# A change to a kernel

A Trainium2 kernel in raw Bass. Each change is traced through the code before it is run; then its result is given, and at the end why.

## The inputs

From the reference program:

~~~python
D_MODEL = 1024
BATCH = 1
SEQ = 1024
DEPTH = 1
CHUNK = 64
D_MIX = D_MODEL
SB_HEADS = 8
SB_HEAD_DIM = 64
D_SB = SB_HEADS * SB_HEAD_DIM
CONV_GROUPS = 8
D_CONV = D_MIX - D_SB
CONV_WIDTH = 3
Q_BLOCK = 128
D_IN_PROJ = 3 * D_SB + 3 * D_CONV
PEER_HEADS = 8
N_KEYS = 128
N_EXPERTS = N_KEYS * N_KEYS
D_KEY = 256
D_HALF = D_KEY // 2
TOPK_HALF = 16
TOPK = 16
TOKEN_BLOCK = 128
EPS = 1e-6
kernel_name = "hymba_stickbreak_shortconv_peer_block"
_drawn_inputs = setup_inputs
def setup_inputs(seed: int = 0) -> dict:
    key = jax.random.key(seed)
    ks = jax.random.split(key, 16)
    f32 = jnp.float32
    def gain(k, n):
        return (1.0 + 0.02 * jax.random.normal(k, (DEPTH, n))).astype(f32)
    return {
        "x": jax.random.normal(ks[0], (BATCH, SEQ, D_MODEL), f32),
        "norm1_g": gain(ks[1], D_MODEL),
        "w_in": jax.random.normal(ks[2], (DEPTH, D_MODEL, D_IN_PROJ), f32) * D_MODEL ** -0.5,
        "q_norm_g": gain(ks[3], SB_HEAD_DIM),
        "k_norm_g": gain(ks[4], SB_HEAD_DIM),
        "conv_w": jax.random.normal(ks[5], (DEPTH, CONV_WIDTH, D_CONV), f32) * CONV_WIDTH ** -0.5,
        "sb_out_g": gain(ks[6], D_SB),
        "conv_out_g": gain(ks[7], D_CONV),
        "w_out": jax.random.normal(ks[8], (DEPTH, D_MIX, D_MODEL), f32) * D_MIX ** -0.5,
        "norm2_g": gain(ks[9], D_MODEL),
        "peer_w_q": jax.random.normal(ks[10], (DEPTH, D_MODEL, PEER_HEADS * D_KEY), f32) * D_MODEL ** -0.5,
        "peer_sub_keys": jax.random.normal(ks[11], (DEPTH, 2, N_KEYS, D_HALF), f32) * D_HALF ** -0.5,
        "peer_u": jax.random.normal(ks[12], (DEPTH, N_EXPERTS, D_MODEL), f32) * D_MODEL ** -0.5,
        "peer_v": jax.random.normal(ks[13], (DEPTH, N_EXPERTS, D_MODEL), f32) * 0.5,
    }
def setup_inputs(seed=0):
    import zlib
    import numpy as np
    out = dict(_drawn_inputs(seed))
    spreads = {}
    factors = {'q_norm_g': 11.161,
     'k_norm_g': 15.521,
     'conv_out_g': 2.81,
     'sb_out_g': 5.178,
     'norm2_g': 3.55}
    for name, (base, spread) in spreads.items():
        noise = np.random.default_rng([zlib.crc32(name.encode()), seed]).standard_normal(out[name].shape)
        drawn = base * np.exp(spread * noise) if base else spread * noise
        out[name] = __import__('jax').numpy.asarray(drawn.astype(out[name].dtype))
    for name, factor in factors.items():
        out[name] = (out[name] * factor).astype(out[name].dtype)
    return out
~~~

## The kernel

This version passes the check below. Parts that the changes do not touch are left out, as marked.

~~~python
from contextlib import ExitStack
import concourse.bass as bass
from concourse import mybir
F32 = mybir.dt.float32
U32 = mybir.dt.uint32
I32 = mybir.dt.int32
ALU = mybir.AluOpType
ACT = mybir.ActivationFunctionType
AX_X = mybir.AxisListType.X
P = 128
D = 1024
S = 1024
BLOCKS = S // P
KD = D // P
HEADS = 8
DH = 64
DSB = HEADS * DH
CH = DSB // P
SCALE = DH ** -0.5
PH = 8
TOPK = 16
NKEYS = 128
PICKS = PH * TOPK
HALF = P // 2
PAIRS = PICKS // 2
QUARTERS = 4
QPICKS = PICKS // QUARTERS
SLOTS = 8
U_HOLD, V_HOLD = 5, SLOTS
TURN = U_HOLD + V_HOLD
CELLS = TURN + 1
W_SLOTS = 3
X_SLOTS = 3
H_SLOTS = 2
G_SLOTS = 4
S_SLOTS = 7
MIX_LAG = 3
PIECES = 48
HELD = 11
EARLY = 32
SPARE = 5
TURN_OVER = SPARE + W_SLOTS
X_AT = (28, 30)
SPARE_END = 4 * TURN_OVER - W_SLOTS
FIRST_HELD = PIECES - HELD
FIRST_ROOM = FIRST_HELD - 6
LOAD_FROM = 8
WARM = 22
EPS = 1e-6
MASKED = -1e30
TAKEN = -3e38
MAGIC = float(0x5F3759DF)
SUPER = (1, 1, 2, 2, 2)
FIRST = [sum(SUPER[:f]) for f in range(len(SUPER))]
REST_BEGIN = 3
WHEN = [(-1, -1, 16), (8, 66, 84), (72, 224, 262), (262, 470, 514), (521, 732, 775)]
RANK_TIME = [0, 2, 4, 7, 9, 11, 14, 15, 17, 20, 25]
RANK_LEAD = 34
RANK_BEGIN = 2
STORE_LATER, LOAD_LATER = 6, 10
X_LATE = 4
H2_AT = {3: 266, 5: 518, 7: 790}
PIECE_K, PIECE_V, PIECE_CONV, PIECE_OUT, PIECE_PEER = 4, 8, 12, 24, 32
EARLY_PICKS, FIRST_GATES, FIRST_PICKS = PIECE_PEER + 5, PIECE_PEER + 8, PIECE_PEER + 10
SOON = TOPK // 2
C_G1, C_CONV, C_GCV, C_GSB, C_GQ, C_GK, C_G2, C_END = 0, 8, 20, 24, 28, 29, 30, 38
def super_of(b):
    return max(f for f in range(len(SUPER)) if FIRST[f] <= b)
def heads_at_once(b):
    return max(1, min(HEADS, S // (P * (b + 1)) // 2 * 2))
def passes(b):
    return HEADS // heads_at_once(b)
PASS0 = [sum(passes(b) for b in range(b0)) for b0 in range(BLOCKS + 1)]
def cell(t):
    return -t * pow(U_HOLD, -1, TURN) % TURN
def home(f, j):
    if j >= FIRST_HELD:
        return "held", j - FIRST_HELD
    if f == 0:
        return ("early", j % CELLS) if j < EARLY else ("stream", 0)
    if f == 1 and j < SPARE_END and j % TURN_OVER < SPARE:
        return "spare", j % TURN_OVER
    if j >= FIRST_ROOM:
        kind, room = divmod(j - FIRST_ROOM, 3)
        if f <= room + 1:
            return ("vals", "keys")[kind], room + 1
    return "stream", 0
STREAM = [(f, j) for f in range(len(SUPER)) for j in range(PIECES) if home(f, j)[0] == "stream"]
PLACED = ([(0, j) for j in range(FIRST_HELD, PIECES)] + [(1, j) for j in range(SPARE)]
          + [(1, j) for j in range(FIRST_ROOM, FIRST_HELD)])
def piece_at(n, j):
    if n == 2 and PIECE_OUT <= j < PIECE_PEER:
        return PIECE_OUT + (0, 1, 4, 5, 2, 3, 6, 7)[j - PIECE_OUT]
    return j
def front_steps(f):
    n, blocks = SUPER[f], range(FIRST[f], FIRST[f] + SUPER[f])
    piece = (2.8, 2.0)[n - 1] * n
    def w(*pieces):
        if n == 1:
            return [(piece, ("w", j)) for j in pieces]
        return [(piece / 2, (half, j)) for j in pieces for half in ("v", "w")]
    def pause(ticks):
        return 0.0, ("pause", ticks)
    main = [(1.0, ("norm", blocks[0]))]
    for b in blocks[1:]:
        main += [pause(X_LATE if b >= X_SLOTS + 2 else 0), (1.0, ("norm", b))]
    main += [pause(1), (6.0, ("root1", blocks[0])), pause(6)]
    main += [(2.0, ("h_scale", b)) for b in blocks] + [pause(2)]
    main += [(3.0, ("h", b)) for b in blocks] + [(3.0, ("hT", b)) for b in blocks] + [pause(4)]
    main += w(*range(PIECE_V)) + [(1.0, ("qk_square", b)) for b in blocks] + w(8)
    main += [(6.0, ("qk_root", blocks[0]))] + w(9, 10) + [(3.0, ("qk_scale", b)) for b in blocks] + w(11)
    conv = []
    for c in range(CH):
        j = PIECE_CONV + 3 * c
        if n == 2 and c == 0:
            conv += w(j, j + 1) + [(3.0, ("qk_turn", blocks[0]))] + w(j + 2)
            conv += [(2.0 * n, ("conv", c)), (3.0, ("qk_turn", blocks[1]))]
        else:
            conv += w(*range(j, j + 3)) + [(2.0 * n, ("conv", c))]
    turns = [(b, p) for b in blocks for p in range(passes(b))]
    if n == 1:
        main += [pause(2), (3.0, ("qk_turn", blocks[0]))]
        attend = []
        for b, p in turns:
            attend += [(4.0, ("scores", b, p)), (6.0, ("stick", b, p)), (3.0, ("turn", b, p)),
                       (2.0, ("values", b, p))]
        attend += [(2.0, ("sb_turn", blocks[0])), (1.0, ("sb_sum", blocks[0])), (4.0, ("root2", blocks[0]))]
        main += conv[:3] + attend[:1] + conv[3:5] + attend[1:2] + conv[5:] + attend[2:3] + [(2.0, ("conv_sum",))]
        rest = attend[3:]
        a = 6 if f else 4
        main += rest[:-a]
        main += w(24) if f == 0 else []
        for step, j in zip(rest[-a:], range(25 if f == 0 else 24, 28)):
            main += [step] + w(j)
        main += rest[len(rest) - a + (4 if f else 3):]
        main += [(1.5, ("add", 1, 0)), (1.5, ("add", 1, 1))]
        main += w(*range(28, 32)) + [(1.5, ("add", 0, 0)), (1.5, ("add", 0, 1))]
    else:
        main += conv[:-3] + [(4.0, ("scores", *turns[0]))] + conv[-3:]
        for s in range(len(turns) + 3):
            if s >= 3:
                b, p = turns[s - 3]
                main += [(2.0, ("values", b, p))]
            if 2 <= s < len(turns) + 2:
                main += [(3.0, ("turn", *turns[s - 2]))]
            if s >= 3 and p == passes(b) - 1:
                main += [(2.0, ("sb_turn", b))]
            if 0 < s < len(turns):
                main += [(4.0, ("scores", *turns[s]))]
            if 1 <= s < len(turns) + 1:
                main += [(6.0, ("stick", *turns[s - 1]))]
            if s == 1:
                main += [(2.0, ("conv_sum",))]
            if s >= 3 and p == passes(b) - 1:
                main += [(1.0, ("sb_sum", b))]
        main += [(4.0, ("root2", blocks[0]))]
        for half in range(2):
            for part in (1, 0):
                j = 24 + 4 * half + 2 * (1 - part)
                main += w(j, j + 1) + [(1.5 * n, ("add", part, half))]
    main += [pause(2 if n == 2 else 0)] + [(4.0, ("x_turn", b)) for b in blocks]
    main += [(2.0 if n == 2 else 0.0, ("g2", blocks[0]))] if f else []
    main += [(1.0, ("h2_square", b)) for b in blocks]
    main += [(4.0, ("h2_root", blocks[0])), (2.0, ("h2", blocks[0]))]
    main += [(0.0, ("h2_copy", blocks[0]))] if f else []
    lag, peers = (1 if f == 0 else 2), []
    for j in range(PIECES - PIECE_PEER + lag):
        if j < PIECES - PIECE_PEER:
            peers += w(PIECE_PEER + j)
        if f == 0 and j % 4 == 0 and j:
            peers.insert(len(peers) - 1, (0.5, ("part", j - lag)))
            peers.insert(len(peers) - 1, (1.0, ("key_scores", j // 4 - 1)))
        elif f == 0 and j == 2:
            peers.insert(len(peers) - 1, (0.5, ("part", j - lag)))
            peers.insert(len(peers) - 1, (0.0, ("key_scores_half",)))
        elif j >= lag:
            peers += [(0.5, ("part", j - lag))]
            if (j - lag) % 4 == 3:
                peers += [(1.0, ("key_scores", (j - lag) // 4))]
    if f:
        split = 1 + max(k for k, (_, step) in enumerate(peers) if step == ("key_scores", 0))
        return main + peers[:split], peers[split:]
    place = {step: 1 + k for k, (_, step) in enumerate(peers)}
    head, e, g, z = (place[step] for step in (("key_scores", 0), ("w", EARLY_PICKS), ("w", FIRST_GATES), ("w", FIRST_PICKS)))
    once = [(1.0, (name, *part)) for name, *part in (
        ("first_rank", 0), ("first_rank", 1), ("first_turn",), ("later_rank",), ("later_sums",), ("gate", 0, 0), ("later_look",),
        ("turn_picks", 0, 0))]
    return (main + peers[:head] + [(0.0, ("h2_copy", 0))] + once[:2] + peers[head:e] + once[2:5] + peers[e:g] + once[5:6]
            + peers[g:z] + once[6:]), peers[z:]
def rank_steps(b, q):
    names = [("rank", 0), ("rank", 1), ("rank", 2), ("combine", 0), ("combine", 1), ("combine", 2), ("gate",),
             ("look_up", 0), ("look_up", 1), ("look_up", 2), ("turn_picks",)]
    return [(1.0, (name, b, q, *part)) for name, *part in names]
VECTOR_RANK = {"rank": 1.9, "combine": 1.9, "look_up": 1.8}
VECTOR_SPARE = 1.2
def vector_load(out):
    busy, over = {}, 0.0
    for tick in range(BLOCKS * PICKS):
        for f, name, *args in out.get(tick, ()):
            n = SUPER[f]
            if name == "stick":
                over += 3.6 * heads_at_once(args[0]) * P * (args[0] + 1) / S
            over += {"root1": 2.4, "hT": 1.4, "qk_root": 2.4 + 1.3 * n, "qk_scale": 1.3, "conv": 1.3 + 0.7 * n, "sb_turn": 0.7,
                     "root2": 2.4, "add": 0.8 * n, "x_turn": 1.4, "h2_root": 2.4, "h2": 2.6}.get(name, 0.0)
        busy[tick] = over
        over = max(0.0, over - VECTOR_SPARE)
    return busy
def timetable():
    out = {}
    for f in range(len(SUPER)):
        a, middle, z = WHEN[f]
        for steps, lo, hi in zip(front_steps(f), (a, middle if f else REST_BEGIN), (middle, z)):
            pauses = sum(step[1] for _, step in steps if step[0] == "pause") if hi > lo else 0
            total, so_far, paused = sum(length for length, _ in steps), 0.0, 0
            for length, step in steps:
                if step[0] == "pause":
                    paused += step[1] if hi > lo else 0
                    continue
                out.setdefault(lo + paused + int((hi - lo - pauses) * so_far / total), []).append((f, *step))
                so_far += length
    for b, tick in H2_AT.items():
        out.setdefault(tick, []).extend([(super_of(b), name, b) for name in ("g2", "h2", "h2_copy")])
    busy = vector_load(out)
    for r in range(1, BLOCKS * QUARTERS):
        before = -2
        b, q = divmod(r, QUARTERS)
        for (_, step), k in zip(rank_steps(b, q), RANK_TIME):
            start = QPICKS * r - RANK_LEAD
            tick = start + k if start >= 0 else RANK_BEGIN + k * (QPICKS * r - 10 - RANK_BEGIN) // RANK_TIME[-1]
            if step[0] in VECTOR_RANK and start >= 0:
                soon = max(before + 1, tick)
                tick = min(range(soon, soon + 4), key=lambda at: (round(busy.get(at, 0.0), 1), at))
                busy[tick] = busy.get(tick, 0.0) + VECTOR_RANK[step[0]]
            before = tick = max(before, tick)
            out.setdefault(tick, []).append((super_of(b), *step))
    return out
STEPS = timetable()
TICKS = BLOCKS * PICKS
END = TICKS + 2 + MIX_LAG
def scored(b, q):
    f = super_of(b)
    return 4 * FIRST[f] + q * SUPER[f] + (b - FIRST[f]) + 1
def nth(b, q):
    return QUARTERS * b + q + 1
def score_slot(b, q):
    return 3 + q if b % 2 else q % 3
def score_slot_before(b, q):
    if b % 2:
        return nth(b - 2, q) if b > 1 else 0
    if q == 3:
        return nth(b, 0)
    return nth(b - 2, 3 if q == 0 else q) if b else 0
def build(nc, x, wstream, chan, keys, table, out):
    with ExitStack() as ctx:
        def sb(name, shape, dt=F32):
            return ctx.enter_context(nc.sbuf_tensor(name, shape, dt))
        def ps(name, shape):
            return ctx.enter_context(nc.psum_tensor(name, shape, F32))
        def sem(name):
            return ctx.enter_context(nc.semaphore(name))
        ring = sb("ring", [P, CELLS, D])
        w_ring = sb("w_ring", [P, W_SLOTS, 1024])
        w_held = sb("w_held", [P, HELD, 1024])
        kT = sb("kT", [P, CH, S])
        vals_sb = sb("vals_sb", [P, BLOCKS, DSB])
        xs = sb("xs", [P, X_SLOTS, D])
        h2r = sb("h2r", [P, H_SLOTS, 2, D])
        hT = sb("hT", [P, KD, 2 * P])
        rb = sb("rb", [P, S])
        rc = sb("rc", [P, S])
        rd = sb("rd", [P, S])
        qT = sb("qT", [P, 2, CH, P])
        cvT = sb("cvT", [P, CH, 2 * P])
        carry = sb("carry", [P, CH, 2])
        idx_t = sb("idx_t", [P, QUARTERS, 2, TOPK], U32)
        gate_t = sb("gate_t", [P, QUARTERS, 2, TOPK])
        scores = sb("scores", [P, S_SLOTS, 512])
        gmask = sb("gmask", [P, G_SLOTS, HALF])
        wmask = sb("wmask", [P, SLOTS, HALF])
        stack = sb("stack", [P, HALF])
        ident = sb("ident", [P, P])
        band = sb("band", [P, P])
        keysT = sb("keysT", [P, 2 * NKEYS])
        ones = sb("ones", [P, 1])
        chan_sb = sb("chan_sb", [P, C_END])
        iota_f = sb("iota_f", [P, TOPK])
        top_v = sb("top_v", [P, 4, TOPK])
        top_i = sb("top_i", [P, 4, TOPK], U32)
        top_f = top_i[:].bitcast(F32)
        sum_v = sb("sum_v", [P, 2, TOPK])
        sum_p = sb("sum_p", [P, 2, TOPK], U32)
        pos = sb("pos", [P, 2, 2, TOPK], U32)
        pos_f = sb("pos_f", [P, 4 * TOPK])
        sel = pos_f[:].rearrange("p (h i k) -> p h i k", h=2, i=2)
        iota_i = pos_f[:, 0:TOPK].bitcast(I32)
        turn_src = sb("turn_src", [P, 2, 2 * TOPK])
        den = sb("den", [P, 2])
        rden = sb("rden", [P, 2])
        ss = sb("ss", [P, 4 * HEADS])
        rs_a = sb("rs_a", [P, 4 * HEADS])
        rs_t = sb("rs_t", [P, 4 * HEADS])
        ss1 = sb("ss1", [P, 2])
        inv1 = sb("inv1", [P, 2])
        invqk = sb("invqk", [P, 4 * HEADS])
        ss2 = sb("ss2", [P, 4])
        inv2 = sb("inv2", [P, 4])
        ssh = sb("ssh", [P, 2])
        invh = sb("invh", [P, 2])
        dots = sb("dots", [P, SLOTS])
        sb_sq = scores[:, 1, :]
        squares = rd
        pq = rd
        turned_over = hT[:].rearrange("p k t -> p (k t)")
        spare = (turned_over[:, 0:S], turned_over[:, S:2 * S])
        acc = ps("acc", [P, D])
        pz = ps("pz", [P, S])
        pt = ps("pt", [P, S])
        po = ps("po", [P, 512])
        small = ps("small", [P, 512])
        pick_cols, sum_cols = small[:, 0:64], small[:, 64:66]
        bank_a, bank_b, bank_c, bank_d = pz[:, 0:512], pz[:, 512:1024], pt[:, 0:512], pt[:, 512:1024]
        chan_in = sem("chan_in")
        consts_in = sem("consts_in")
        cleared = sem("cleared")
        ident_set = sem("ident_set")
        ones_set = sem("ones_set")
        band_set = sem("band_set")
        stack_set = sem("stack_set")
        iota_set = sem("iota_set")
        x_in = [sem(f"x_in{i}") for i in range(2)]
        w_in = [sem(f"w_in{i}") for i in range(W_SLOTS)]
        early_in = [sem(f"early_in{i}") for i in range(CELLS)]
        held_in = sem("held_in")
        spare_in = [sem(f"spare_in{i}") for i in range(SPARE)]
        room_in = sem("room_in")
        piece_done = sem("piece_done")
        x_squared = sem("x_squared")
        norm1 = sem("norm1")
        h_ready = sem("h_ready")
        h_turned = sem("h_turned")
        hT_ready = sem("hT_ready")
        q_kept = sem("q_kept")
        k_kept = sem("k_kept")
        v_kept = sem("v_kept")
        qk_sq = sem("qk_sq")
        qk_summed = sem("qk_summed")
        qk_norm = sem("qk_norm")
        qk_turned = sem("qk_turned")
        qkT_ready = sem("qkT_ready")
        xc_kept = sem("xc_kept")
        u_ready = sem("u_ready")
        cv_ready = sem("cv_ready")
        cvT_ready = sem("cvT_ready")
        cv_ss = sem("cv_ss")
        z_psum = sem("z_psum")
        beta_ready = sem("beta_ready")
        a_ready = sem("a_ready")
        a_turned = sem("a_turned")
        aT_ready = sem("aT_ready")
        av_done = sem("av_done")
        sb_squared = sem("sb_squared")
        sb_summed = sem("sb_summed")
        sbT_ready = sem("sbT_ready")
        added = sem("added")
        x_turned = sem("x_turned")
        h2T_ready = sem("h2T_ready")
        h2_squared = sem("h2_squared")
        invh_ready = sem("invh_ready")
        pq_ready = sem("pq_ready")
        s_part = sem("s_part")
        s_ready = sem("s_ready")
        s_half = sem("s_half")
        idx_ready = sem("idx_ready")
        idx_turned = sem("idx_turned")
        idx_kept = sem("idx_kept")
        soon_ready = sem("soon_ready")
        soon_turned = sem("soon_turned")
        soon_kept = sem("soon_kept")
        gate_kept = sem("gate_kept")
        sum_kept = sem("sum_kept")
        gate_arg = sem("gate_arg")
        gate_exp = sem("gate_exp")
        h2_ready = sem("h2_ready")
        h2_copied = sem("h2_copied")
        uv_in = [sem(f"uv_in{i}") for i in range(SLOTS)]
        dots_done = sem("dots_done")
        gmask_ready = sem("gmask_ready")
        gelu_done = sem("gelu_done")
        wmask_ready = sem("wmask_ready")
        pair_done = sem("pair_done")
        acc_free = sem("acc_free")
        x_free = sem("x_free")
        half_summed = sem("half_summed")
        last_half = sem("last_half")
        g2_set = sem("g2_set")
        y_out = [sem(f"y_out{i}") for i in range(2)]
        own_v = sem("own_v")
        def wait(eng, s, value):
            if value > 0:
                eng.wait_ge(s, value)
        def grid(ap, n):
            return ap.rearrange("p (a b) -> p a b", a=n)
        def spread(ap, n):
            return ap.unsqueeze(2).to_broadcast([ap.shape[0], ap.shape[1], n])
        def heads_of(b, p):
            m, n = heads_at_once(b), P * (b + 1)
            return [(h, 0 if m == 1 else (h % 2) * 512 + (h % m) // 2 * n) for h in range(p * m, (p + 1) * m)]
        def weights(f, j):
            kind, at = home(f, j)
            if kind == "keys":
                return kT[:, :, 2 * P * at:2 * P * (at + 1)]
            if kind == "vals":
                return vals_sb[:, 2 * at:2 * at + 2, :].rearrange("p t d -> p (t d)")
            if kind == "held":
                return w_held[:, at, :]
            if kind == "early":
                return ring[:, at, :]
            if kind == "spare":
                return (xs[:, 2, :], h2r[:, 1, 0, :], h2r[:, 1, 1, :],
                    scores[:, 3:5, :].rearrange("p s d -> p (s d)"), scores[:, 5:7, :].rearrange("p s d -> p (s d)"))[at]
            return w_ring[:, STREAM.index((f, j)) % W_SLOTS, :]
        def conv_banks(n, c):
            return (po[:], bank_a, bank_b) if n == 2 and c % 2 == 0 else (po[:], bank_c, bank_d)
        def conv_room(n):
            flat = (qT[:, 1, :, :].rearrange("p c t -> p (c t)"), scores[:, 1:3, :].rearrange("p s d -> p (s d)"))[n - 1]
            wide = n * P
            return flat[:, 0:wide], flat[:, wide:2 * wide], flat[:, 2 * wide:3 * wide + 2]
        def sticks(b, p):
            f = super_of(b)
            return (rb, rc) if SUPER[f] == 1 or (PASS0[b] + p - PASS0[FIRST[f]]) % 2 == 0 else spare
        def span(ap, b):
            m, n = heads_at_once(b), P * (b + 1)
            return ap[:, 0:n] if m == 1 else grid(ap[:], 2)[:, :, 0:m // 2 * n]
        def by_head(ap, b, lo, hi):
            m, n = heads_at_once(b), P * (b + 1)
            if m == 1:
                return ap[:, lo:n + hi]
            return grid(ap[:], 2)[:, :, 0:m // 2 * n].rearrange("p k (a n) -> p k a n", n=n)[:, :, :, lo:n + hi]
        def raw(i):
            return (rd[:], cvT[:].rearrange("p c t -> p (c t)"))[i]
        def place(t):
            b, q, r, i = t // PICKS, t % PICKS // QPICKS, t % QPICKS // 2, t % 2
            return b, q, i, r
        def staged(b):
            return rb if b % 2 else h2r[:, 0, 0, :]
        def g2_place(b):
            return pz if b else acc
        def finish_tick(b):
            return PICKS * (b + 1) + 1
        block = ctx.enter_context(nc.Block())
        @block.sync
        def _(sp):
            def source(f, j):
                here = wstream[piece_at(SUPER[f], j)]
                return here.rearrange("p (c d) -> p c d", c=CH) if home(f, j)[0] == "keys" else here
            def piece(m):
                if m >= W_SLOTS:
                    f, j = STREAM[m - W_SLOTS]
                    sp.wait_ge(piece_done, f * PIECES + j + 1)
                f, j = STREAM[m]
                sp.dma_start(weights(f, j), source(f, j)).then_inc(w_in[m % W_SLOTS], 16)
            def early_piece(j):
                wait(sp, piece_done, j - CELLS + 1)
                sp.dma_start(weights(0, j), source(0, j)).then_inc(early_in[j % CELLS], 16)
            def placed_piece(f, j):
                kind, at = home(f, j)
                landed = spare_in[at] if kind == "spare" else {"held": held_in, "vals": room_in, "keys": room_in}[kind]
                sp.dma_start(weights(f, j), source(f, j)).then_inc(landed, 16)
            def load_x(b):
                wait(sp, x_free, b - X_SLOTS + 1)
                sp.dma_start(xs[:, b % X_SLOTS, :], x[b * P:(b + 1) * P, :]).then_inc(x_in[b % 2], 16)
            def store(b):
                for half in range(1 + (b == BLOCKS - 1)):
                    cols = slice(512 * half, D if b < BLOCKS - 1 else 512 * half + 512)
                    sp.wait_ge((acc_free, last_half)[half], (b + 1, 1)[half])
                    sp.dma_start(out[b * P:(b + 1) * P, cols], staged(b)[:, cols]).then_inc(y_out[b % 2], 16)
            def front(f, name, *args):
                if name == "w":
# ... lines 479 to 492 left out
                    if f == 1 and j in X_AT:
                        sp.wait_ge(piece_done, PIECES + SPARE_END - SPARE + 1)
                        load_x(2 + X_AT.index(j))
            for b in range(SUPER[0]):
                load_x(b)
            sp.dma_start(chan_sb[:], chan).then_inc(chan_in, 16)
# ... lines 499 to 501 left out
            for k in range(-1, END):
                for step in STEPS.get(k, ()):
                    front(*step)
                for b in range(BLOCKS):
                    if k == min(finish_tick(b) + (0 if b % 2 else STORE_LATER), END - 1):
                        store(b)
                    if b >= X_SLOTS + 1 and k == finish_tick(b - X_SLOTS - 1) + MIX_LAG + (0 if b % 2 else LOAD_LATER):
                        load_x(b)
            for i in range(2):
                sp.wait_ge(y_out[i], 16 * (BLOCKS // 2 + i))
        @block.gpsimd
        def _(pool):
# ... lines 514 to 544 left out
        def _(pe):
            def turn(dst, src, tiles):
                for t in range(tiles):
                    mm = nc.tensor.transpose(dst[:, t * P:(t + 1) * P], src[:, t * P:(t + 1) * P], ident[:])
                return mm
            def by_rows(w, o, left, k0, first, last):
                for k in range(2):
                    mm = nc.tensor.matmul(o, left(k0 + k), w[:, k * 512:(k + 1) * 512],
                                          start=first and k == 0, stop=last and k == 1)
                return mm
            def by_columns(w, o, n, half_turned=0, ks=range(KD)):
                for k in ks:
                    if half_turned and k % 4 == 0:
                        pe.wait_ge(h2T_ready, half_turned + k // 4)
                    left = w[:, k // 2, k % 2 * P:(k % 2 + 1) * P] if len(w.shape) == 3 else w[:, k * P:(k + 1) * P]
                    mm = nc.tensor.matmul(o, left, hT[:, k, 0:n * P],
                                          start=(k == 0), stop=(k == KD - 1))
                return mm
            def key_scores(f, j):
                n, c = SUPER[f], j % 4
                pe.wait_ge(pq_ready, 16 * f + j - PIECE_PEER + 1)
                if c == 0:
# ... lines 567 to 575 left out
            def product(f, j, begins=True, ends=True):
                n, b0 = SUPER[f], FIRST[f]
                if begins:
                    product_waits(f, j)
# ... lines 580 to 582 left out
                if j < PIECE_CONV:
                    banks = ((bank_a, bank_b), (bank_c, bank_d), (bank_a, bank_b))[j // 4]
                    for i in blocks:
                        mm = by_rows(w, banks[i], lambda k: hT[:, k, i * P:(i + 1) * P], 2 * (j % 4),
                                     j % 4 == 0, j % 4 == 3)
                elif j < PIECE_OUT:
# ... lines 589 to 602 left out
            def product_waits(f, j):
                n, b0 = SUPER[f], FIRST[f]
                kind, at = home(f, j)
                if kind == "stream":
# ... lines 607 to 647 left out
            def g2_rows(b):
                for k in range(KD):
                    mm = nc.tensor.matmul(g2_place(b)[:, k * P:(k + 1) * P],
                                          chan_sb[:, C_G2 + k:C_G2 + k + 1].to_broadcast([P, P]), ident[:],
                                          start=True, stop=True)
                mm.then_inc(g2_set, 1)
            def front(f, name, *args):
                n, b0 = SUPER[f], FIRST[f]
                b = args[0] if args else 0
                i = b - b0
                if name == "h":
# ... lines 659 to 663 left out
                    for half in range(2):
                        cols = slice(512 * half, 512 * half + 512)
                        turn((pt, pz)[i][:, cols], (rb, rc)[i][:, cols], KD // 2).then_inc(h_turned, 1)
                if name == "v":
                    product(f, args[0], ends=False)
                if name == "w":
                    product(f, args[0], begins=n == 1)
                if name == "part":
                    key_scores(f, PIECE_PEER + args[0])
                if name == "qk_turn":
                    pe.wait_ge(qk_norm, b + 1)
                    pe.wait_ge(k_kept, f + 1)
                    wait(pe, qkT_ready, 2 * b)
                    turn(pt, (rb, rc)[i], 8).then_inc(qk_turned, 1)
                if name == "conv_sum":
                    pe.wait_ge(cvT_ready, 4 * f + 4)
# ... lines 680 to 685 left out
                    mm.then_inc(cv_ss, 1)
                if name == "scores":
                    p, keys_n = args[1], P * (b + 1)
                    pe.wait_ge(qkT_ready, 2 * b + 2)
# ... lines 690 to 706 left out
                    for h, o in here if m == 1 else ():
                        for lo in range(0, keys_n, 512):
                            hi = min(keys_n, lo + 512)
                            mm = nc.tensor.matmul(pz[:, o + lo:o + hi], query(h), key(h, lo, hi), start=True,
                                                  stop=hi < keys_n)
                        mm = nc.tensor.matmul(pz[:, o + keys_n - P:o + keys_n], ident[:], band[:],
                                              start=False, stop=True)
                    mm.then_inc(z_psum, 1)
                if name == "turn":
                    p = args[1]
                    pe.wait_ge(a_ready, PASS0[b] + p + 1)
# ... lines 718 to 721 left out
                    for h, o in heads_of(b, p):
                        mm = turn(pt[:, o:o + P * (b + 1)], here[:, o:o + P * (b + 1)], b + 1)
                    mm.then_inc(a_turned, 1)
                if name == "values":
                    p = args[1]
                    pe.wait_ge(aT_ready, PASS0[b] + p + 1)
# ... lines 728 to 737 left out
                if name == "sb_sum":
# ... lines 739 to 743 left out
                    mm.then_inc(sb_summed, 1)
                if name == "x_turn":
                    for half in range(2):
                        pe.wait_ge(added, 4 * b0 + (3 + half if n == 1 else 8))
                        turn((pz, pt)[i][:, half * 512:(half + 1) * 512], xs[:, b % X_SLOTS, half * 512:(half + 1) * 512],
                             4).then_inc(x_turned, 1)
                if name == "g2":
# ... lines 751 to 775 left out
            def small_bank(what):
                wait(pe, idx_kept, small_uses["picks"])
                wait(pe, gate_kept, small_uses["picks"])
                wait(pe, sum_kept, small_uses["sums"])
                small_uses[what] += 1
            def mix(p):
# ... lines 782 to 791 left out
                for half in range(2):
                    for i in range(2):
                        slot = (2 * p + i) % SLOTS
                        mm = nc.tensor.matmul(acc[HALF * i:HALF * i + HALF, half * 512:(half + 1) * 512],
                                              wmask[:, slot, :],
                                              ring[:, cell(2 * p + i) + 1, half * 512:(half + 1) * 512],
                                              start=False, stop=(p % PAIRS == PAIRS - 1))
                    if p == BLOCKS * PAIRS - 1 and half == 0:
                        mm.then_inc(half_summed, 1)
                mm.then_inc(pair_done, 1)
# ... lines 802 to 804 left out
            for _ in range(WARM):
                turn(acc, ident, 1)
            pe.wait_ge(chan_in, 16)
            g2_rows(0)
            for k in range(-1, END):
                done = k - MIX_LAG
                if done % 2 == 0 and 0 < done <= TICKS:
                    mix(done // 2 - 1)
                for step in STEPS.get(k, ()):
                    if step == (0, "w", PIECE_PEER):
                        pe.wait_ge(consts_in, 16)
                    front(*step)
        @block.scalar
        def _(act):
            copy = ACT.Copy
            def front(f, name, *args):
                n, b0 = SUPER[f], FIRST[f]
                b = args[0] if args else 0
                i = b - b0
# ... lines 824 to 844 left out
                if name == "qk_square":
                    act.wait_ge(k_kept, f + 1)
                    nc.scalar.activation((rc, rb)[i][:], raw(i), ACT.Square).then_inc(qk_sq, 1)
                if name == "qk_turn":
                    act.wait_ge(qk_turned, b + 1)
                    nc.scalar.activation(qT[:, i, :, :], grid(bank_c, CH), copy,
# ... lines 851 to 860 left out
                if name == "conv":
# ... lines 862 to 866 left out
                    nc.scalar.activation(cvT[:, c, 0:n * P], raw_cv, copy,
                                         scale=chan_sb[:, C_GCV + c:C_GCV + c + 1]).then_inc(cvT_ready, 1)
                if name == "scores":
                    p = args[1]
                    act.wait_ge(z_psum, PASS0[b] + p + 1)
                    act.wait_ge(qk_turned, b0 + n)
                    first = PASS0[b] + p - (n - 1)
                    wait(act, a_turned, max(first, PASS0[b0]))
                    stay, leave = sticks(b, p)
                    nc.scalar.activation(span(leave, b), span(pz, b), ACT.Sigmoid, scale=-SCALE)
                    nc.scalar.activation(span(stay, b), span(pz, b), ACT.Sigmoid, scale=SCALE).then_inc(beta_ready, 1)
                if name == "turn":
                    p = args[1]
                    act.wait_ge(a_turned, PASS0[b] + p + 1)
# ... lines 881 to 899 left out
                if name == "key_scores_half":
                    act.wait_ge(s_part, 2)
                    act.wait_ge(invh_ready, 1)
                    nc.scalar.activation(scores[:, score_slot(0, 0), 0:256], bank_a[:, 0:256], copy,
                                         scale=invh[:, 0:1]).then_inc(s_half, 1)
                if f == 0 and name == "key_scores" and args[0] == 0:
                    act.wait_ge(s_part, 4)
                    nc.scalar.activation(scores[:, score_slot(0, 0), 256:512], bank_b[:, 256:512], copy,
                                         scale=invh[:, 0:1]).then_inc(s_ready, 1)
                    nc.scalar.activation(dots[:, 1:2], ones[:], ACT.Exp)
                elif name == "key_scores":
                    q = args[0]
                    act.wait_ge(s_part, 16 * f + 4 * q + 4)
                    for t in range(n):
                        act.wait_ge(invh_ready, f + 1)
                        wait(act, idx_ready, score_slot_before(b0 + t, q))
                        nc.scalar.activation(scores[:, score_slot(b0 + t, q), :], (bank_a, bank_b)[t], copy,
                                             scale=invh[:, t:t + 1]).then_inc(s_ready, 1)
                if name == "h2_square":
# ... lines 919 to 930 left out
            def gate_mask(p):
                if 2 * p % QPICKS == 0:
                    b, q, _, _ = place(2 * p)
                    act.wait_ge(gate_kept, nth(b, q))
                for t in (2 * p, 2 * p + 1):
                    b, q, i, r = place(t)
                    a = nc.scalar.activation(gmask[:, t % G_SLOTS, :], stack[:], copy,
                                             scale=gate_t[:, q, i, r:r + 1])
                a.then_inc(gmask_ready, 1)
            def weigh(p):
                lo = 2 * p % SLOTS
                act.wait_ge(dots_done, 2 * p + 2)
                nc.scalar.activation(dots[:, lo:lo + 2], dots[:, lo:lo + 2], ACT.Gelu).then_inc(gelu_done, 1)
                act.wait_ge(gmask_ready, p + 1)
                act.wait_ge(gelu_done, p + 1)
                for t in (2 * p, 2 * p + 1):
                    slot = t % SLOTS
                    a = nc.scalar.activation(wmask[:, slot, :], gmask[:, t % G_SLOTS, :], copy,
                                             scale=dots[:, slot:slot + 1])
                a.then_inc(wmask_ready, 1)
            def finish(b):
                cols = slice(0, D if b < BLOCKS - 1 else 512)
                if b < BLOCKS - 1:
                    act.wait_ge(pair_done, (b + 1) * PAIRS)
                else:
                    act.wait_ge(half_summed, 1)
                    act.wait_ge(y_out[b % 2], 16 * (b // 2))
                nc.scalar.activation(staged(b)[:, cols], acc[:, cols], copy).then_inc(acc_free, 1)
            act.wait_ge(ones_set, 1)
            nc.scalar.activation(dots[:, 0:1], ones[:], ACT.Sigmoid)
            for k in range(-1, END):
                if k % 2 == 0 and 0 < k <= TICKS:
                    weigh(k // 2 - 1)
                for step in STEPS.get(k, ()):
                    if step == (0, "qk_turn", 0):
                        act.wait_ge(chan_in, 16)
                    front(*step)
                for b in range(BLOCKS):
                    if k == finish_tick(b):
                        finish(b)
# ... lines 971 to 975 left out
        def _(dve):
            V = nc.vector
            count = {"here": 0}
            def step(ins):
                ins.then_inc(own_v, 1)
                count["here"] += 1
            def settle(but=0):
                wait(dve, own_v, count["here"] - but)
# ... lines 984 to 1002 left out
            def stick(b, p):
                dve.wait_ge(beta_ready, PASS0[b] + p + 1)
                n = P * (b + 1)
                stay, leave = sticks(b, p)
                for h, o in heads_of(b, p):
                    back = leave[:, o:o + n][:, ::-1]
                    step(V.tensor_tensor_scan(back, back, back, 1.0, ALU.mult, ALU.bypass))
                settle()
                a = by_head(stay, b, 0, -1)
                V.tensor_tensor(a, a, by_head(leave, b, 1, 0), ALU.mult).then_inc(a_ready, 1)
            def best(c, lo):
                return sum_v[:, c, lo:lo + 8]
            def add_lists(room):
                first = top_v[:, 0:4:2, :].unsqueeze(3).to_broadcast([P, 2, TOPK, TOPK])
                second = top_v[:, 1:4:2, :].unsqueeze(2).to_broadcast([P, 2, TOPK, TOPK])
                step(V.tensor_tensor(room.rearrange("p (h i j) -> p h i j", h=2, i=TOPK), first, second, ALU.add))
            def first_rank(h):
                lists = (2 * h, 2 * h + 1)
                here = lambda c: scores[:, score_slot(0, 0), c * NKEYS:(c + 1) * NKEYS]
                few = rc[:, 64 * h:64 * h + 64]
                match = rc[:, 256 + 128 * h:384 + 128 * h].rearrange("p (i k a) -> p i k a", i=2, k=SOON)
# ... lines 1024 to 1028 left out
                for c in lists:
                    step(V.max(top_v[:, c, 0:8], here(c)))
                for c in lists:
                    settle(1)
# ... lines 1033 to 1038 left out
                settle(1)
                step(V.max(best(h, 0), few))
                settle()
                step(V.max_index(sum_p[:, h, 0:8], best(h, 0), few))
# ... lines 1043 to 1059 left out
            def first_turn():
                dve.wait_ge(soon_turned, 1)
                V.tensor_copy(idx_t[:, 0, :, 0:SOON], grid(pick_cols, 2)[:, :, 0:SOON]).then_inc(soon_kept, 1)
            def later_rank():
                here = lambda c: scores[:, score_slot(0, 0), c * NKEYS:(c + 1) * NKEYS]
                for c in range(4):
                    step(V.match_replace(here(c), top_v[:, c, 0:8], here(c), TAKEN))
                for c in range(4):
                    settle(3)
                    step(V.max(top_v[:, c, 8:16], here(c)))
                for c in range(4):
                    settle(3)
                    step(V.max_index(top_i[:, c, 8:16], top_v[:, c, 8:16], here(c)))
            def later_sums():
                room = scores[:, score_slot(0, 0), :]
                sums = lambda c: room[:, c * 256:(c + 1) * 256]
                settle()
# ... lines 1077 to 1080 left out
                for c in range(2):
                    settle(1)
                    step(V.max(best(c, 8), sums(c)))
                for c in range(2):
                    settle(1)
# ... lines 1086 to 1112 left out
            def rank(b, q, part):
                here = lambda c: scores[:, score_slot(b, q), c * NKEYS:(c + 1) * NKEYS]
                mine = ((0, 1), (2, 3), range(4))[part]
                if part == 0:
                    dve.wait_ge(s_ready, scored(b, q))
                n = len(mine)
                if part < 2:
                    for c in mine:
                        step(V.max(top_v[:, c, 0:8], here(c)))
                    for c in mine:
                        settle(n - 1)
# ... lines 1124 to 1127 left out
                if part == 2:
                    for c in mine:
                        settle(n - 1)
                        step(V.max(top_v[:, c, 8:16], here(c)))
                    for c in mine:
                        settle(n - 1)
                        step(V.max_index(top_i[:, c, 8:16], top_v[:, c, 8:16], here(c)))
            def combine(b, q, part):
                room = scores[:, score_slot(b, q), :]
                sums = lambda c: room[:, c * 256:(c + 1) * 256]
                if part == 0:
# ... lines 1139 to 1141 left out
                    for c in range(2):
                        step(V.max(best(c, 0), sums(c)))
                if part == 1:
                    for c in range(2):
# ... lines 1146 to 1150 left out
                if part == 2:
                    for c in range(2):
                        settle(1)
                        step(V.max(best(c, 8), sums(c)))
                    for c in range(2):
                        settle(1)
                        step(V.max_index(sum_p[:, c, 8:16], best(c, 8), sums(c)))
            def look_up(b, q, part):
                room = scores[:, score_slot(b, q), :]
                match = room.rearrange("p (c k a) -> p c k a", c=2, k=TOPK)
                at = lambda h: pos_f[:, 32 * h:32 * h + 32]
                def matches(h):
                    step(V.tensor_tensor(grid(room, 32), iota_f[:].unsqueeze(1).to_broadcast([P, 32, TOPK]),
                                         spread(at(h), TOPK), ALU.is_equal))
                def times(h):
                    step(V.tensor_tensor(match, match, top_f[:, 2 * h:2 * h + 2, :].unsqueeze(2)
                                         .to_broadcast([P, 2, TOPK, TOPK]), ALU.mult))
                def looked_up(h):
                    step(V.tensor_reduce(at(h), grid(room, 32), AX_X, ALU.add))
# ... lines 1170 to 1200 left out
            def front(f, name, *args):
                n, b0 = SUPER[f], FIRST[f]
                b = args[0] if args else 0
                i = b - b0
                if name == "root1":
                    dve.wait_ge(x_squared, b0 + n)
                    inverse_root(inv1[:, 0:n], ss1[:, 0:n], n, 1.0 / D, done=norm1)
                if name == "hT":
                    for half in range(2):
                        k = slice(4 * half, 4 * half + 4)
                        dve.wait_ge(h_turned, 2 * b + half + 1)
                        V.tensor_tensor(hT[:, k, i * P:(i + 1) * P], grid((pt, pz)[i][:, 512 * half:512 * half + 512], 4),
                                        spread(chan_sb[:, C_G1 + 4 * half:C_G1 + 4 * half + 4], P),
                                        ALU.mult).then_inc(hT_ready, 1)
# ... lines 1215 to 1257 left out
                if name == "add":
# ... lines 1259 to 1264 left out
                    for t in range(n):
                        o = ((bank_c, bank_d), (bank_a, bank_b))[part][half if n == 1 else t]
                        row = xs[:, (b0 + t) % X_SLOTS, half * 512:(half + 1) * 512]
                        V.scalar_tensor_tensor(row, o, inv2[:, 2 * t + part:2 * t + part + 1], row, ALU.mult,
                                               ALU.add).then_inc(added, 1)
                if name == "x_turn":
                    for half in range(2):
                        dve.wait_ge(x_turned, 2 * b + half + 1)
                        V.tensor_tensor(hT[:, 4 * half:4 * half + 4, i * P:(i + 1) * P],
                                        grid((pz, pt)[i][:, half * 512:(half + 1) * 512], 4),
                                        spread(chan_sb[:, C_G2 + 4 * half:C_G2 + 4 * half + 4], P),
# ... lines 1276 to 1307 left out
                if name == "turn_picks":
                    q = args[1]
                    dve.wait_ge(idx_turned, nth(b, q))
                    if b:
                        dve.wait_ge(gmask_ready, ((b - 1) * PICKS + (q + 1) * QPICKS) // 2)
                    turned = grid(pick_cols, 2)
                    new = SOON if b == q == 0 else 0
# ... lines 1315 to 1321 left out
            def dot(t):
                b, _, i, _ = place(t)
                u = ring[:, cell(t), :]
                if t % PICKS == 0:
                    dve.wait_ge(h2_copied, b + 1)
                dve.wait_ge(uv_in[t % SLOTS], 16 * (t // SLOTS + 1))
                V.tensor_tensor_reduce(u, u, h2r[:, b % H_SLOTS, i, :], 1.0, 0.0, ALU.mult, ALU.add,
                                       dots[:, t % SLOTS:t % SLOTS + 1]).then_inc(dots_done, 1)
            def finish_half(b):
                dve.wait_ge(pair_done, (b + 1) * PAIRS)
                dve.wait_ge(y_out[b % 2], 16 * (b // 2))
                V.tensor_copy(staged(b)[:, 512:D], acc[:, 512:D]).then_inc(last_half, 1)
# ... lines 1334 to 1337 left out
            for k in range(-1, END):
                for s in STEPS.get(k, ()):
                    if s == (0, "hT", 0):
                        dve.wait_ge(chan_in, 16)
                    front(*s)
                if 0 <= k < TICKS:
                    dot(k)
                if k == finish_tick(BLOCKS - 1):
                    finish_half(BLOCKS - 1)
def kernel(x, norm1_g, w_in, q_norm_g, k_norm_g, conv_w, sb_out_g, conv_out_g, w_out, norm2_g, peer_w_q,
           peer_sub_keys, peer_u, peer_v):
# ... lines 1349 to 1351 left out
    def by_rows(w):
        n = w.shape[1] // 512
        w = w.reshape(4, 2, P, n, 512).transpose(3, 0, 2, 1, 4)
        return w.reshape(4 * n, P, 1024)
    def by_columns(w):
        n = w.shape[1] // P
        return w.reshape(KD, P, n, P).transpose(2, 1, 0, 3).reshape(n, P, 1024)
    def conv_first(pieces):
        return pieces.reshape(2, 2, 2, P, 1024)[:, ::-1].transpose(1, 0, 2, 3, 4).reshape(8, P, 1024)
# ... lines 1361 to 1364 left out
    part = [a["w_in"][:, i * DSB:(i + 1) * DSB] for i in range(6)]
# ... lines 1366 to 1380 left out
    ins = [nc.dram_tensor(k, v.shape, F32, kind="ExternalInput").ap() for k, v in arrays.items()]
    out = nc.dram_tensor("y_out_dram", (S, D), F32, kind="ExternalOutput").ap()
# ... lines 1383 to 1386 left out
~~~

## The check

Each version is built for the chip and then run in the instruction-level simulator with its race detector on. The run must end, and the outputs must be finite and agree with the reference within bounds. A version can fail by a data race, a semaphore race, a deadlock, NaN or inf, wrong values, a read of memory that it has not written, or a refusal by the build. The simulator fills memory that was never written with NaN and refuses most reads of bytes that still belong to an earlier tile. The race detector takes semaphore waits and drains, with what follows from them, as order. Queue order serves between TensorE's matmuls and transposes, except in the row-tile case below; on another engine it does not order a compute instruction's write after an earlier compute instruction's read, whatever the distance. It also counts as data races, when nothing orders them, two engines on one PSUM bank and 32-partition quadrant, reads included; two matmuls from different row tiles of one tiling mode into one bank and quadrant; and two Pool instructions in which different Q7 cores both read or both write the same 16 partitions, the cores being counted from each operand's start partition. A wait on an engine's compute instruction covers its earlier compute instructions. Most reads of SBUF or PSUM bytes last written under another tensor's name are refused, padding included.

## Change 1, to the kernel above

~~~diff
--- before.py
+++ after.py
@@ -53,7 +53,7 @@
 SUPER = (1, 1, 2, 2, 2)
 FIRST = [sum(SUPER[:f]) for f in range(len(SUPER))]
 REST_BEGIN = 3
-WHEN = [(-1, -1, 16), (8, 66, 84), (72, 224, 262), (262, 470, 514), (521, 732, 775)]
+WHEN = [(-1, -1, 16), (8, 66, 84), (72, 212, 258), (262, 470, 514), (521, 726, 775)]
 RANK_TIME = [0, 2, 4, 7, 9, 11, 14, 15, 17, 20, 25]
 RANK_LEAD = 34
 RANK_BEGIN = 2
@@ -205,6 +205,28 @@
         busy[tick] = over
         over = max(0.0, over - VECTOR_SPARE)
     return busy
+TENSOR_TIME = {"w": 1.85, "v": 1.85, "scores": 1.8, "values": 1.4, "turn": 1.6, "hT": 0.9, "qk_turn": 0.9, "x_turn": 1.1,
+               "key_scores": 1.4, "part": 0.3}
+TENSOR_TICK, TENSOR_SUM, TENSOR_LATE = 2.68, 0.97, 1.0
+def levelled(wanted):
+    out, queues, late = {}, [[] for _ in SUPER], 0.0
+    for tick in sorted(wanted):
+        for step in wanted[tick]:
+            queues[step[0]].append((tick, step))
+    for tick in range(min(wanted), BLOCKS * PICKS):
+        late = max(0.0, late + TENSOR_SUM - TENSOR_TICK) if tick >= 0 else 0.0
+        for queue in queues:
+            while queue and queue[0][0] <= tick:
+                step = queue[0][1]
+                needs = TENSOR_TIME.get(step[1], 0.0) if tick >= 0 else 0.0
+                if needs and late + needs > TENSOR_LATE + TENSOR_TIME["w"]:
+                    break
+                if step[1] == "hT" and step[0] and queues[step[0] - 1]:
+                    break
+                late += needs
+                out.setdefault(tick, []).append(step)
+                queue.pop(0)
+    return out
 def timetable():
     out = {}
     for f in range(len(SUPER)):
@@ -218,6 +240,7 @@
                     continue
                 out.setdefault(lo + paused + int((hi - lo - pauses) * so_far / total), []).append((f, *step))
                 so_far += length
+    out = levelled(out)
     for b, tick in H2_AT.items():
         out.setdefault(tick, []).extend([(super_of(b), name, b) for name in ("g2", "h2", "h2_copy")])
     busy = vector_load(out)
~~~

### Trace

1. The hunks in order.
   - `WHEN`: super 2 goes from (72, 224, 262) to (72, 212, 258), and super 4's middle from 732 to 726. Only tick positions change.
   - New `TENSOR_TIME`, `TENSOR_TICK`, `TENSOR_SUM`, `TENSOR_LATE` and `levelled`: one queue per super. A step with a listed cost is held while `late + needs > 2.85`, and `late` drains 2.68 - 0.97 = 1.71 a tick.
   - `out = levelled(out)` runs before the `H2_AT` and rank steps are added, so it holds none of those.
   - No buffer, bank, shape or semaphore is new. What changes is the order of steps of different supers on each engine's queue, and their position against `dot`, `weigh`, `mix` and rank.

2. Within one super the queue is a FIFO, and ticks are appended in rising order. Can two steps of one super swap? `queue.pop(0)` with `break` keeps their order. That closes hazards inside a super: `piece_done` counts, `conv` rooms, and attention on `rb`/`rc`.

3. Super 0: the main part is all at tick -1, where `needs` is 0, so nothing is held. The rest runs from 3 to 16 with pieces 43 to 47, some parts and two `key_scores`: about 14 units against 13 × 1.71 = 22. It ends near 16. `("rank", 0)` for r=1 sits at tick 2, and `key_scores(0, 1)` is still at -1. r=2 starts at 64 - 34 = 30. This closes.

4. Does levelling push `key_scores(f, 0)` behind the rank that waits `s_ready`? VectorE would then stall before `dot`, ScalarE would stall at `weigh` (`dots_done`), and neither would move.
   - f=2: 377 length units over 140 - 15 = 125 ticks, 0.332 a unit. The attention stretch (36.6 units of work in 42 ticks) drains the earlier backlog. The last six pieces with parts and key scores need 24.8 in 9 ticks (15.3 + 2.85), so they are about 4 ticks late: tick 216. Rank r=8 starts at 222.
   - f=3: 0.380 a unit, about 2.6 ticks late: 473 against 478.
   - f=4: 0.374 a unit, about 2.7 ticks late: 729 against 734.
   - f=1: see step 6; near 73 against 94.
   All four close.

5. `key_scores(2, 3)` reuses score slot 0 and waits `idx_ready` for `nth(2, 0)` = 9. Rank r=8's look-ups fall near 237 to 242, and the step is last in the window ending at 258, so about 257. Blocks 4 and 6 have ends 514 and 775 against starts 478 and 734. These close. `load_x(2)` and `load_x(3)` are issued at f=1 pieces 28 and 30, near ticks 60 and 62, ahead of `norm` at 72.

6. Super 1 by hand. 201.4 units over 58 - 15 = 43 ticks give 0.2135 a unit; `hT` lands at 19 and the first `w` at 8 + 13 + 3.2 = 24. TensorE work after that is 48 × 1.85 = 88.8 for pieces, 9.6 for the two attention turns, 0.9 + 1.1 for turns, 16 × 0.3 = 4.8 for parts and 4 × 1.4 = 5.6 for key scores: 110.8. Arrivals in the piece phases are about 3 a tick, so a backlog persists through the short attention stretch. Even granting the full 2.85 allowance at once, the last step is not before 24 + (110.8 - 2.85)/1.71 = 87. Skipped ticks (pieces of 1.85 with carry above 1.0) put it nearer 89. The unlevelled plan ended it before 84.

7. Super 2 starts at 72. `norm` is at 72, `h_scale` at 72 + 7 + 8 × 0.332 = 81, `h` of block 2 at 72 + 9 + 12 × 0.332 = 84, `h` of block 3 at 85, and `hT` at 86 and 87. The guard is `if step[1] == "hT" and step[0] and queues[step[0] - 1]: break`. Does it hold `h`? No: `h` has no entry in `TENSOR_TIME`, so `needs` is 0, and its name is not `hT`. So `h` is emitted at 84 and 85 while super 1's last steps come at 87 or later; only `hT` is held.

8. What does `h` do? In TensorE's `front`, under `if name == "h":` the printed end is `turn((pt, pz)[i][:, cols], (rb, rc)[i][:, cols], KD // 2).then_inc(h_turned, 1)`. Lines 659 to 663 are left out, so its waits are not visible; that the body still belongs to `h` is the natural reading, since VectorE has the separate `hT` step that waits `h_turned`. Block 3 (i=1) writes all of `pz`. Super 1's key scores are read by ScalarE from `(bank_a, bank_b)[t]`, which is `bank_a`, the first half of `pz`.

9. In the earlier version (0.363 a unit) `h` came at 85 and 86, after super 1's last step before 84. Now TensorE meets `h` of block 3 before the final `key_scores` of super 1. The passing order needs ScalarE's read of `bank_a` for `key_scores(1, 3)` to precede the overwrite, since two engines on one bank and quadrant collide (the Trainium skill's PSUM page). Two forms are possible.
   - TensorE's `h` waits on a completed count of super 1, such as `s_ready` reaching 8 or `pq_ready` reaching 32. Its last increments need `w`, `part` and `key_scores` steps that stand behind `h` on the same TensorE queue. TensorE's matmuls run in program order, so that wait is never met: a hang.
   - The order comes only through `h_ready`. Then `h` passes, and TensorE's `key_scores(1, 3)` writes `bank_a` again before VectorE's delayed `hT` has read the turned rows: a race or wrong `hT`.

10. Could `hT` be let through earlier to save the second form? It waits for `queues[1]` to be empty, so VectorE reads `pz` only after super 1's last step, with TensorE's later `bank_a` writes already queued. The guard leaves the PSUM turn exposed.

11. Remaining places. Super 2 ends about 258 and super 3 starts at 262, with its `h` near 280; the `H2_AT` step at 266 uses `pz` after super 2's last key scores. Super 3 ends 514 against 521. These boundaries have slack; super 1 to super 2 overlaps.

12. Weighing. The inversion at ticks 84 to 89 follows from printed arithmetic, and rank margins hold. The failure mode depends on unprinted waits in `h`. Two allocations sharing `pz` across a boundary make a wait on super 1's completed key scores the likelier form, so TensorE would stop at `h` of block 2 or 3 behind counts only its own later steps can raise. A race on `pz` is second. The forecast is a deadlock, with a pass left open if TensorE's turn belongs to `hT`.

Verdict before the run: it deadlocks (chance of passing: 27 in 100).

### Result

The version failed with a data race.

~~~text
PsumBankConflict: PSUM bank conflict (core 0): PE WRITE(pt) and the earlier Activation READ(pt) both use PSUM bank 5, partitions 0-31, and nothing orders them: the earlier instruction is Activation instruction #306 and engine PE is only synchronized with Activation instructions through #302.
Prior Instruction I-12584 : ACT Activation wait:S[s_part]>=24 out=[dt.float32@rd_set+768:[[1024, 128], [1, 128]]] in=[dt.float32@pt_set+512:[[1024, 128], [1, 128]], 0, 1, 0] func=ActivationFunctionType.Copy  update:S[pq_ready]++1
Current Instruction I-6710 :  PE Matmult out=[dt.float32@pt_set+512:[[1024, 128], [1, 128]]] in=[dt.float32@ident_set:[[128, 128], [1, 128]], dt.float32@rb_set+512:[[1024, 128], [1, 128]]] start_tensor_calc=True stop_tensor_calc=True is_transpose=True tile_size=(128, 128) tile_position=(0, 0) 
~~~

## Trying a fix

Step 7 finds the misplaced `h`, but the race lies on `pt`, not on the `pz` of steps 8 and 9. PE I-6710 reads `rb_set+512` and writes `pt_set+512`: `h` of block 2, i=0, second half. Activation I-12584, instruction #306, read that bank after `s_part>=24` and raised `pq_ready`; it is likely the copy of piece 43 into `rd+768`. PE knows Activation only through #302. `key_scores` of super 1 waits for `pq_ready`, up to 32 for piece 47, but levelling leaves those steps behind the free `h` at tick 84. The guard names only `hT`. A repair must queue `h` behind all of super 1. Holding `h` there covers `pt` and `pz`, and the queue keeps `hT` behind; a `pq_ready` wait inside `h` would deadlock.

~~~diff
--- before.py
+++ after.py
@@ -222,5 +222,5 @@
                 if needs and late + needs > TENSOR_LATE + TENSOR_TIME["w"]:
                     break
-                if step[1] == "hT" and step[0] and queues[step[0] - 1]:
+                if step[1] == "h" and step[0] and queues[step[0] - 1]:
                     break
                 late += needs
~~~

Queue 1 is visited before queue 2, so `h` follows super 1's final `key_scores` even within one tick, and its `pq_ready` waits cover the Activation reads of `pt`. No count or space changes. The risk is `h` of block 3 on `pz`: the gap to Activation's last `bank_a` read shrinks, and its order rests on a left-out wait, likely on `s_ready`. The earlier version needed such a wait too, so a pass is likelier than not. Chance of passing: 70 in 100.

The patched version passed the check.

The run confirms that queueing `h` behind all of super 1's steps removes the reported race; the patched version was not run on a chip. The patch cures the fault and keeps the levelling, but gives up the overlap of super 2's `h` with super 1's tail. The try's claim that a `pq_ready` wait inside `h` would deadlock is too broad: it holds for a count that needs a product queued behind `h`, such as 32 if piece 47 is still behind it, but not for a count whose products TensorE has already issued. That `pz` is ordered by a wait on `s_ready` is a guess at left-out lines. `TENSOR_TIME` still charges the turn to `hT`, though TensorE does it in `h`: a place to mend.

## Why change 1 failed

The rule is from the message and the Trainium skill's PSUM page: a TensorE write against a ScalarE read in one bank and quadrant, at the same time, is a collision, and the read mostly returns wrong data; the check counts the pair wherever nothing orders it. Before the change, the tick plan put the turn after super 1's `key_scores` and their waits. A chip would be harmed if the two overlap in time or the write lands first.

The trace in hindsight. Steps 7 and 10 found the cause: `h` escapes both the cost table and the guard, which "leaves the PSUM turn exposed". Steps 8 and 9 looked only at block 3 and `pz`, while the race is reported at block 2's turn, earlier in the order.

Step 12 went wrong for block 2's turn, where the race is reported: "a wait on super 1's completed key scores the likelier form". No printed line makes `h` wait on `s_ready` or `pq_ready`; the wait was supposed, then ranked above the race. The one printed TensorE wait on `pq_ready` is in `key_scores`, which the change lets fall behind `h`, so the protecting wait was visibly moved past the write. That pointed to a race, and the message shows PE reaching the turn.

Step 9's second form is not the reported fault: it made the hazard a later write before `hT` reads, instead of the turn itself against ScalarE's earlier read. The failing run neither shows nor excludes that later write; the patched version rules it out by order, since super 1's steps are all issued before the turn. Step 6's last tick is an estimate; the result agrees with its overlap but does not fix the number.

To carry over. When a scheduler delays some steps and lets others pass, check that its guard names the step whose engine writes the shared PSUM bank, and whether the waits that ordered that bank's earlier readers sit in steps now issued after it.
